# A change to a kernel

A Trainium2 kernel in raw Bass. Each change is traced through the code before it is run; then its result is given, and at the end why.

## The inputs

From the reference program:

~~~python
D_MODEL = 1024
BATCH = 1
SEQ = 256
DEPTH = 1
DEC_BATCH = 8
DEC_SEQ = 4
PAST_LEN = 2048
PAGE_SIZE = 128
ML_H = 4
ML_DK = 128
ML_DV = 128
ML_W = ML_H * ML_DV
MLSTM_CHUNK = 64
GD_H = 4
GD_DK = 128
GD_DV = 128
GD_W = GD_H * GD_DV
GD_CONV_CH = 2 * GD_H * GD_DK + GD_W
CONV_W = 4
GDN_CHUNK = 64
XA_H = 4
XA_DH = 128
XA_W = XA_H * XA_DH
MEM_LEN = 256
N_GROUPS = 4
EXPERTS_PER_GROUP = 4
N_EXPERTS = N_GROUPS * EXPERTS_PER_GROUP
TOP_K_IN_GROUP = 2
D_EXPERT = 512
EPS = 1e-6
IN_SIZES = (ML_H * ML_DK, ML_H * ML_DK, ML_W, ML_H, ML_H, ML_W,
            GD_CONV_CH, GD_H, GD_H, GD_W,
            XA_W,
            D_MODEL, D_MODEL, D_MODEL)
N_IN = sum(IN_SIZES)
kernel_name = 'hybrid_mlstm_gdn_memxattn_hmoe_step'
~~~

The reference program's inputs, by name, type and shape:

~~~text
x_prompt: float32 [1, 256, 1024]
x_sample: float32 [8, 4, 1024]
mem_prompt: float32 [1, 256, 1024]
cache_mem_k: float32 [1, 8, 256, 4, 128]
cache_mem_v: float32 [1, 8, 256, 4, 128]
state_mlstm_C: float32 [1, 8, 4, 128, 128]
state_mlstm_n: float32 [1, 8, 4, 128]
state_mlstm_m: float32 [1, 8, 4]
state_gdn_S: float32 [1, 8, 4, 128, 128]
state_gdn_conv: float32 [1, 8, 3, 1536]
norm_mix: float32 [1, 1024]
w_in: float32 [1, 1024, 7696]
b_igate: float32 [1, 4]
b_fgate: float32 [1, 4]
mlstm_norm: float32 [1, 512]
conv_w: float32 [1, 4, 1536]
a_log: float32 [1, 4]
dt_bias: float32 [1, 4]
gdn_norm: float32 [1, 128]
mem_norm: float32 [1, 1024]
w_mem_kv: float32 [1, 1024, 1024]
w_br_mlstm: float32 [1, 512, 1024]
w_br_gdn: float32 [1, 512, 1024]
w_br_xattn: float32 [1, 512, 1024]
w_out: float32 [1, 1024, 1024]
norm_ffn: float32 [1, 1024]
w_router_group: float32 [1, 1024, 4]
b_router_group: float32 [1, 4]
w_router_expert: float32 [1, 1024, 16]
b_router_expert: float32 [1, 16]
w_exp_gate: float32 [1, 16, 1024, 512]
w_exp_up: float32 [1, 16, 1024, 512]
w_exp_down: float32 [1, 16, 512, 1024]
final_norm: float32 [1024]
~~~

## The kernel

This version passes the check below. Parts that the changes do not touch are left out, as marked.

~~~python
from contextlib import ExitStack
import numpy as np
import concourse.bass as bass
from concourse import mybir
F32 = mybir.dt.float32
I32 = mybir.dt.int32
ALU = mybir.AluOpType
ACT = mybir.ActivationFunctionType
AX = mybir.AxisListType
D = 1024
KD = D // 128
SEQ, NB, DS = 256, 8, 4
NS = NB * DS
T = SEQ + NS
TILES = [(0, 128), (128, 128), (SEQ, NS)]
# ... lines 16 to 25 left out
G, EG = 4, 4
E = G * EG
SLOTS = 64
EPS = 1e-6
NEG = -1e30
RING, UNIT = 6, 4096
# ... lines 32 to 35 left out
PASSES = -(-T // SLOTS)
# ... lines 37 to 45 left out
C_ID, C_NEGP, C_NEGS, C_LVL = 0, 128, 256, 288
C_SEL = C_LVL + LEVELS * 128
C_BROW = C_SEL + H * 128
C_BCOL = C_BROW + NB * NS
C_IOTA = C_BCOL + NB
C_TRI = C_IOTA + SLOTS
C_FIRST = C_TRI + 128
C_N = C_FIRST + 3 * EG
C_RST = C_N
# ... lines 55 to 61 stand in the diff
    t[:, C_ID:C_ID + 128] = s == l
    t[:, C_NEGP:C_NEGP + 128] = np.where((s // L == l // L) & (s <= l), 0, NEG)
    t[:NS, C_NEGS:C_NEGS + NS] = np.where((s // DS == l // DS) & (s <= l), 0, NEG)[:NS, :NS]
# ... lines 65 to 78 left out
def bc(ap, *shape):
    return ap.to_broadcast(list(shape))
def build(nc, a, out):
    ctx = ExitStack()
    def sb(name, *shape):
        return ctx.enter_context(nc.sbuf_tensor(name, list(shape), F32))
    def sem(name):
        return ctx.enter_context(nc.semaphore(name))
    ring = sb("ring", 128, RING, UNIT)
    cst = sb("cst", 128, C_N)
# ... lines 89 to 94 left out
    PS = ctx.enter_context(nc.psum_tensor("PS", [128, 8, 512], F32))
    ident = cst[:, C_ID:C_ID + 128]
# ... lines 97 to 107 left out
    def place(start, *shape):
        n = int(np.prod(shape[1:]))
        assert start + n <= ARENA, (start, shape)
        v = arena[0:shape[0], start:start + n]
        if len(shape) == 3:
            v = v.rearrange("p (a b) -> p a b", b=shape[2])
        if len(shape) == 4:
            v = v.rearrange("p (a b c) -> p a b c", b=shape[2], c=shape[3])
        return v, start + n
# ... lines 117 to 133 left out
    rst = tiny(128, 3)
    negmax = tiny(128, H)
    psumx = tiny(128, H)
    COL_RS, COL_W, COL_IW, COL_EN, COL_G, COL_B, COL_EG, COL_KD = range(8)
    full = [sem(f"full{b}") for b in range(8)]
    free = [sem(f"free{b}") for b in range(8)]
# ... lines 140 to 150 left out
    def dstep(ins):
        steps["dve"] += 1
        ins.then_inc(dve_step, 1)
        nc.vector.wait_ge(dve_step, steps["dve"])
# ... lines 155 to 158 left out
    S = {}
    def sg(name):
        if name not in S:
            S[name] = sem(name)
        return S[name]
# ... lines 164 to 189 left out
    B0 = p
# ... lines 191 to 195 left out
    M0 = p
# ... lines 197 to 263 left out
    kds = cst[0:NS, C_SEL:C_SEL + W]
    vns = cst[0:NS, C_LVL + 256:C_LVL + 256 + W]
    Ss[0], q = spare(S0_, 128, NB, DH)
    Ss[1], q = spare(q, 128, NB, DH)
    Ss[2], q = spare(0, 128, NB, DH)
    Ss[3], q = spare(q, 128, NB, DH)
    vnb[1], q = spare(q, NS, NB, DH)
    x2, p = place(ARENA - 3 * D, 128, 3, D)
    sid = ctx.enter_context(nc.sbuf_tensor("sid", [128, 6], mybir.dt.uint32))
    xrows = nc.dram_tensor("moe_in", (E * SLOTS, D), F32, kind="Internal").ap()
    zrows = nc.dram_tensor("moe_out", (E * SLOTS, D), F32, kind="Internal").ap()
    hT_flat = hT[:, :, :].rearrange("p a b -> p (a b)")
    PAIR_STEP = B1
    h2p, p = place(B0, 128, 3, D)
    assert p <= PAIR_STEP
    x2T = hT[:, :, :]
    hg, p = place(M0, 128, KD, 4 * SLOTS)
    assert PAIR_STEP + UNIT <= M0 and p <= ARENA - 3 * D
# ... lines 282 to 288 stand in the diff
    actb = brT[0][:, :, :].rearrange("p a b -> p (a b)")[:, 512:1024].rearrange("p (a b) -> p a b", a=2)
    actT = [brT[0][:, :, :].rearrange("p a b -> p (a b)")[:, 256 * j:256 * j + 256] for j in range(2)]
# ... lines 291 to 305 stand in the diff
    rtmp = tiny(128, 3, 4)
    rt1 = tiny(128, 12, 3)
    msk = tiny(128, 3, E)
    not_in = tiny(128, 3, EG)[:, :, 0:2 * FIRST_PAIRS]
    first_rank = tiny(128, 3, EG)[:, :, 0:2 * FIRST_PAIRS]
    rkm = tiny(128, 3, E)
    le4 = tiny(128, 3, E)
# ... lines 313 to 339 left out
    for kind, j, n in (("br", 0, 0), ("gate", 0, 0), ("gate", 0, 1), ("gate", 2, 0), ("br", 2, 0), ("gate", 2, 1),
                       ("gate", 1, 0), ("gate", 1, 1), ("br", 1, 0)):
# ... lines 342 to 354 left out
    def unit(name):
        return ring[:, unit_no[name] % RING0, :]
    GROUP = [("xT", j, (5, 6, 7, 5)[j]) for j in range(4)] + [("gu", e, e % 2) for e in range(4)]
    GROUP += [("aT", e, 2) for e in range(4)] + [("dn", j, 3 + j % 2) for j in range(4)]
    g_uses, g_count = {}, [0] * 8
# ... lines 360 to 368 stand in the diff
                   for s_ in range(8)]
    def pair_no(kind, e, g):
        return 6 * g + G_PAIRS.index(("gu", e) if kind in "gu" else ("d", e // 2))
    def gslot(kind, e, g):
        return PAIR_SLOTS[pair_no(kind, e, g) % NPAIR] + ((kind == "u") if kind in "gu" else e % 2)
    def gunits(s_):
        if s_ < RING:
            return ring[:, s_:s_ + 2, :]
        return arena[:, 0:2 * PAIR_STEP].rearrange("p (a b) -> p a b", a=2)[:, :, 0:UNIT]
    def gunit(kind, e, g):
        s_ = gslot(kind, e, g)
        return ring[:, s_, :] if s_ < RING else arena[:, (s_ - RING) * PAIR_STEP:(s_ - RING) * PAIR_STEP + UNIT]
    def pair_rows(rows, pr_, g):
        r = SLOTS * (EG * g + 2 * pr_)
        return rows[r:r + 2 * SLOTS, :]
    def z_written(pr_, p, g):
        return sg(f"z_out{pr_}"), Z_SIGNALS[pr_] * p + 16 * g
    def gready(kind, e, p, g):
        s_ = gslot(kind, e, g)
        before = slot_before[s_] // RING0 + 1
# ... lines 389 to 395 stand in the diff
    def gtaken(kind, j, p, g):
        b, n = g_order(kind, j, p, g)
        return free[b], n
    def moved(kind, j, p, g):
        b, n = g_order(kind, j, p, g)
        return free[b], n + 1
    def gbank(kind, j):
        return PS[:, g_uses[(kind, j)][0], :]
    def gfull(kind, j):
        return full[g_uses[(kind, j)][0]]
    def gfree(kind, j):
        return free[g_uses[(kind, j)][0]]
# ... lines 408 to 413 left out
    def _(pe):
        def use(name, b):
            uses[name] = (b, count[b])
            if count[b]:
                pe.wait_ge(free[b], count[b])
# ... lines 419 to 434 left out
        pe.transpose(o[:, 0:NV], vrow, ident[0:NV, 0:NV]).then_inc(full[6], 1)
        pe.wait_ge(sg("xin4"), 16)
        turn_rows(4, (2, 3))
        def samples(o, src, chunks, w, done):
# ... lines 439 to 442 left out
            ins.then_inc(done, 1)
# ... lines 444 to 456 left out
        pe.wait_ge(*taken(("xT", 4, 1)))
# ... lines 458 to 485 left out
        pe.wait_ge(*taken(("xT", 2, 1)))
# ... lines 487 to 544 left out
        for t, (t0, n) in enumerate(TILES):
# ... lines 546 to 617 left out
        pe.transpose(o[0:NB * H + H, 0:128], nst, ident).then_inc(full[3], 1)
# ... lines 619 to 645 left out
        for t, (t0, n) in enumerate(TILES):
# ... lines 647 to 710 left out
        pe.transpose(o[:, 0:128], hcs, ident).then_inc(full[7], 1)
# ... lines 712 to 763 left out
        for t, (t0, n) in enumerate(TILES):
# ... lines 765 to 894 left out
        def turn_mixed(t, hf):
# ... lines 896 to 898 left out
            if t == 2:
                pe.transpose(o[:, 0:128], mixs[:, hf, :], ident).then_inc(full[hf], 1)
# ... lines 901 to 906 left out
        for nn in range(2):
# ... lines 908 to 934 left out
        def keep_busy(n):
            pe.wait_ge(free[3], count[3])
# ... lines 937 to 959 left out
        pe.wait_ge(sg("msk"), 1)
        pe.wait_ge(sg("ones"), 1)
        o = use("rank", 2)
        for t, (t0, n) in enumerate(TILES):
# ... lines 964 to 967 left out
        for u, (t0, n) in enumerate(TILES):
# ... lines 969 to 973 left out
        def pick_rows(pr_):
            pe.wait_ge(sg("h2p"), 3)
            pe.wait_ge(sg("pick"), pr_ + 1)
            for hf in range(2):
                pe.wait_ge(*gtaken("xT", 2 * pr_ + hf, 0, 0))
# ... lines 979 to 984 left out
                ins.then_inc(gfull("xT", 2 * pr_ + hf), 1)
        def turn_slots(pr_, p, g):
# ... lines 987 to 989 left out
            pe.wait_ge(*((sg(f"xg{pr_}"), 16 * (3 * p + g)) if g else
                         (sg(f"xf{pr_}"), 16 * (p + (pr_ >= FIRST_PAIRS)))))
            for hf in range(2):
                pe.wait_ge(*gtaken("xT", 2 * pr_ + hf, p, g))
                o = gbank("xT", 2 * pr_ + hf)
                for c in range(4):
                    ins = pe.transpose(o[:, 128 * c:128 * c + 128],
                                       xg[pr_][:, 512 * hf + 128 * c:512 * hf + 128 * c + 128], ident)
                ins.then_inc(gfull("xT", 2 * pr_ + hf), 1)
        def group(p, g):
            if g == 0:
                turn_slots(0, p, 0)
            for e in range(EG):
# ... lines 1003 to 1008 stand in the diff
                    turn_act(0, p, g)
                    turn_act(1, p, g)
                if e == 3 and g < G - 1:
                    turn_slots(1, p, g + 1)
# ... lines 1013 to 1019 stand in the diff
            pe.wait_ge(*gtaken("gu", e, p, g))
            o = gbank("gu", e)
            w = gunits(gslot("g", e, g))
            for k in range(KD):
                if e % 2 == 0 and k % 4 == 0:
                    pe.wait_ge(*moved("xT", e + k // 4, p, g))
# ... lines 1026 to 1030 left out
        def turn_act(e, p, g):
            pe.wait_ge(sg("act"), (4 * p + g) * 4 + (e + 1))
            pe.wait_ge(*gtaken("aT", e, p, g))
            o = gbank("aT", e)
# ... lines 1035 to 1044 stand in the diff
                    for x in range(2):
                        pe.wait_ge(*gready("d", 2 * pr_ + x, p, g))
                pe.wait_ge(*gtaken("dn", 2 * pr_ + nn, p, g))
                o = gbank("dn", 2 * pr_ + nn)
                for c in range(4):
                    hf, cc = c // 2, c % 2
                    for x in range(2):
                        w = gunit("d", 2 * pr_ + x, g)[:, D * c + 512 * nn:D * c + 512 * nn + 512]
                        ins = pe.matmul(o[64 * x:64 * x + 64, :],
                                        actT[2 * pr_ + x][:, 128 * cc + 64 * hf:128 * cc + 64 * hf + 64], w,
                                        start=(c == 0), stop=(c == 3))
                ins.then_inc(gfull("dn", 2 * pr_ + nn), 1)
# ... lines 1057 to 1065 left out
    def _(sp):
# ... lines 1067 to 1069 left out
        sp.dma_start(ident, a["table"][:, C_ID:C_ID + 128]).then_inc(sg("id_in"), 16)
        for j in (3, 4):
            sp.dma_start(xin[:, j, :], a["mem_prompt"][0, 128 * (j - 3):128 * (j - 2), :]).then_inc(sg(f"xin{j}"), 16)
        r = 0
        for x, n in ((a["norm_mix"][0], KD), (a["mem_norm"][0], KD), (a["mlstm_norm"][0], H),
                     (a["gdn_norm"][0], 1), (a["norm_ffn"][0], KD)):
            sp.dma_start(vrow[r:r + n, :], x.rearrange("(r c) -> r c", c=128)).then_inc(sg("vrow_in"), 16)
# ... lines 1077 to 1082 left out
        for j, (t0, n) in enumerate(TILES):
            x = a["x_prompt"][0, t0:t0 + n, :] if j < 2 else a["x_sample"].rearrange("b s d -> (b s) d")
            sp.dma_start(xin[0:n, j, :], x).then_inc(sg(f"xin{j}"), 16)
        load_unit(1, *units[1])
        sp.dma_start(cst[:, C_NEGP:C_N], a["table"][:, C_NEGP:C_N]).then_inc(sg("cst_in"), 16)
# ... lines 1088 to 1092 left out
        def last_reader(q, p):
            g, j = divmod(q, 6)
            kind, e = G_PAIRS[j]
            return gfilled("gu", e, p, g) if kind == "gu" else gfilled("dn", 2 * e + 1, p, g)
        def load_pair(q, p):
            first = isinstance(p, int)
            g, j = divmod(q, 6)
            kind, e = G_PAIRS[j]
            s_ = PAIR_SLOTS[q % NPAIR]
            if q >= NPAIR:
# ... lines 1103 to 1108 stand in the diff
                sp.wait_ge(*filled(("hbT", 2)))
                sp.wait_ge(sg("kv_out"), 32)
            else:
                for x in (s_, s_ + 1):
                    sp.wait_ge(*filled(unit_last[units[slot_before[x]][0]]))
            for kd_, ex in ((("g", e), ("u", e)) if kind == "gu" else (("d", 2 * e), ("d", 2 * e + 1))):
                w = a[{"g": "w_exp_gate", "u": "w_exp_up", "d": "w_exp_down"}[kd_]][0, EG * g + ex]
# ... lines 1116 to 1120 left out
                if q == 6 * G - 1:
                    sp.dma_start(dst[:, :, 0:512], src[:, :, 0:512]).then_inc(sg("d_half"), 16)
                else:
                    sp.dma_start(dst, src).then_inc(ring_full[gslot(kd_, ex, g)], 16)
            if q == NPAIR - 1:
                sp.wait_ge(sg("x_out"), 96 * (p + 1))
                for pr_ in range(FIRST_PAIRS if first else 0, 2):
                    sp.dma_start(xg[pr_], pair_rows(xrows, pr_, 0)).then_inc(sg(f"xf{pr_}"), 16)
            if q == 6 * G - 1:
                for ex in (2, 3):
                    src = a["w_exp_down"][0, EG * g + ex].rearrange("(c p) n -> p c n", p=128)
                    dst = gunit("d", ex, g).rearrange("p (c n) -> p c n", c=4)
                    sp.dma_start(dst[:, :, 512:1024], src[:, :, 512:1024]) \
                        .then_inc(ring_full[gslot("d", ex, g)], 16)
# ... lines 1135 to 1144 stand in the diff
            if n >= RING0:
                sp.wait_ge(*filled(unit_last[units[n - RING0][0]]))
            load_unit(n, name, src)
            if unit_no["gout"] <= n < unit_no["gout"] + 2:
                r = 512 * (n - unit_no["gout"])
                sp.dma_start(xrows[r:r + 512, :].rearrange("(p c) n -> p c n", p=128), bc(zrow, 128, 4, D)) \
                    .then_inc(sg("zeroed"), 16)
        load_pairs(0)
        sp.wait_ge(sg("flag"), 1)
# ... lines 1154 to 1166 stand in the diff
        small_in = sg("small_in")
        for dst, src in ((bias4[:, 0:1], a["b_igate"][0]), (bias4[:, 1:2], a["b_fgate"][0]),
                         (bias4[:, 2:3], a["dt_bias"][0]), (bias4[:, 3:4], a["a_log"][0])):
            pool.dma_start(dst, src.rearrange("(n a) -> n a", a=1)).then_inc(small_in, 16)
        pool.dma_start(brb[:, 0:G], a["b_router_group"][0].partition_broadcast(128)).then_inc(small_in, 16)
        pool.dma_start(brb[:, G:20], a["b_router_expert"][0].partition_broadcast(128)).then_inc(small_in, 16)
        pool.dma_start(rset, a["table"][0:H, C_RST:C_RST + T]).then_inc(small_in, 16)
# ... lines 1174 to 1241 left out
        for t, (t0, n) in enumerate(TILES):
            x = a["x_prompt"][0, t0:t0 + n, :] if t < 2 else a["x_sample"].rearrange("b s d -> (b s) d")
            pool.dma_start(x2[0:n, t, :], x).then_inc(sg("x2_in"), 16)
# ... lines 1245 to 1247 left out
        pool.dma_start(gfin, a["final_norm"].partition_broadcast(128)).then_inc(sg("gfin_in"), 16)
        ticks = [0]
        def waited(p):
            if not isinstance(p, int):
                pool.wait_ge(sg("tick"), POOL_TICKS * (p - 1) + (ticks[0] + 1))
                pool.tensor_tensor(tick, ident[0:1, 0:1], ident[0:1, 0:1], ALU.mult).then_inc(sg("tick"), 1)
                ticks[0] += 1
        def scatter_rows():
            for t, (t0, n) in enumerate(TILES):
                for k in range(2):
# ... lines 1258 to 1271 stand in the diff
        def slots_group(p, g):
            if g == 0:
                pool.wait_ge(sg("x_out"), 96 * (p + 1))
                for pr_ in range(2):
                    pool.wait_ge(*gfilled("xT", 2 * pr_ + 1, p, 0))
                    read_slots(pr_, p, 1)
            for pr_ in range(2):
# ... lines 1279 to 1296 stand in the diff
        pool.wait_ge(sg("sid"), 1)
        scatter_rows()
        for g in range(G):
            slots_group(0, g)
        pool.wait_ge(sg("flag"), 1)
# ... lines 1302 to 1315 stand in the diff
    @block.scalar
    def _(act):
        def run(o, i, f, **kw):
            return act.activation(o, i, f, **kw)
        act.preload_act_table_set("natural_log_exp_and_others")
# ... lines 1321 to 1330 left out
        def copy_out(name, o, i, scale=1.0, wait=True):
            if wait:
                act.wait_ge(*filled(name))
            run(o, i, ACT.Copy, scale=scale).then_inc(freed(name), 1)
        def rows_out(name, t, o, scale, f=ACT.Copy, done=None):
# ... lines 1336 to 1338 left out
            else:
                for c in range(4):
                    ins = run(o[0:NS, t, 128 * c:128 * c + 128], bank_of((name, t))[NS * c:NS * c + NS, 0:128], f,
                              scale=scale)
            ins.then_inc(done or freed((name, t)), 1)
        for name, o in (("kvK", memk), ("kvV", memv)):
            for m in range(2):
                act.wait_ge(*filled((name, m)))
                act.mul(o[:, m, :], bank_of((name, m)), rstd[:, 3 + m:4 + m]).then_inc(freed((name, m)), 1)
# ... lines 1348 to 1352 left out
        run(ROW_B, bank_of("gates")[96:100, 0:T], ACT.Exp, scale=-1.0).then_inc(sg("rowB"), 1)
        act.wait_ge(sg("rowZ"), 1)
        astep(run(ROW_E, ROW_E, ACT.Exp))
        run(ROW_E, ROW_E, ACT.Ln, bias=1.0).then_inc(sg("rowL"), 1)
        for t, (t0, n) in enumerate(TILES):
            rows_out("q", t, q_t, 1.0)
        for t, (t0, n) in enumerate(TILES):
            rows_out("k", t, k_t, QSCALE)
        act.wait_ge(sg("rowX"), 1)
        run(STK_EN, ROW_M, ACT.Exp, scale=-1.0)
# ... lines 1363 to 1365 left out
        run(STK_KD, ROW_KD, ACT.Exp).then_inc(sg("rows"), 1)
        act.preload_act_table_set("exp_and_others")
        for t, (t0, n) in enumerate(TILES):
# ... lines 1369 to 1378 left out
        for t, (t0, n) in enumerate(TILES):
# ... lines 1380 to 1388 left out
            for h in range(H):
                ins = run(dx[0:n, h * n:(h + 1) * n], bank_of(("dl", t))[0:n, h * n:(h + 1) * n], ACT.Exp,
                          bias=cols[0:n, t, COL_RS, h:h + 1])
# ... lines 1392 to 1412 left out
            run(hs4[0:n, 4, :], hs4[0:n, 3, :], ACT.Exp, scale=-0.5).then_inc(sg("ms_r"), 1)
        act.wait_ge(*filled(("haT", 2)))
        run(rowG, ROW_G, ACT.Copy).then_inc(sg("rowG"), 1)
        copy_out("nT", nrow, bank_of("nT")[0:NB * H + H, 0:128])
        act.preload_act_table_set("exp_and_others")
        def gate_out(t):
# ... lines 1419 to 1422 left out
            run(gtmp[:, 0:wd], bank_of(("gout", t))[:, 0:wd], ACT.Tanh, scale=0.5).then_inc(sg("gout_e"), 1)
# ... lines 1424 to 1429 left out
        for t, (t0, n) in enumerate(TILES):
# ... lines 1431 to 1436 left out
        for t, (t0, n) in enumerate(TILES):
# ... lines 1438 to 1446 left out
        for i in range(2):
# ... lines 1448 to 1450 left out
            for h in range(H):
                name = ("xs", i, h // 2)
                ins = run(pr[:, h, :], bank_of(name)[:, MEM * (h % 2):MEM * (h % 2) + MEM], ACT.Exp,
                          bias=negmax[:, h:h + 1], accum_out=psumx[:, h:h + 1])
# ... lines 1455 to 1490 left out
        for t, (t0, n) in enumerate(TILES):
# ... lines 1492 to 1499 left out
            run(hs4[0:n, 2:4, :], hs4[0:n, 0:2, :], ACT.Exp, scale=-0.5).then_inc(sg("gss_r"), 1)
# ... lines 1501 to 1506 left out
            for h in range(H):
                ins = run(dG[0:n, h * n:(h + 1) * n], bank_of(("dG", t))[0:n, h * n:(h + 1) * n], ACT.Exp,
                          bias=cols[0:n, t, COL_G, h:h + 1])
# ... lines 1510 to 1537 left out
            run(hs4[0:n, 7, :], hs4[0:n, 6, :], ACT.Exp, scale=-0.5).then_inc(sg("gs_r"), 1)
# ... lines 1539 to 1541 left out
        for nn in range(2):
# ... lines 1543 to 1547 left out
        def rms_x2(t, n, where):
            astep(run(where[0:n, :], x2[0:n, t, :], ACT.Square, accum_out=rst[0:n, t:t + 1]))
            astep(run(rst[0:n, t:t + 1], rst[0:n, t:t + 1], ACT.Ln, scale=1.0 / D, bias=EPS))
            run(rst[0:n, t:t + 1], rst[0:n, t:t + 1], ACT.Exp, scale=-0.5).then_inc(sg("rst"), 1)
        act.preload_act_table_set("natural_log_exp_and_others")
        for i, t in enumerate((0, 2, 1)):
# ... lines 1554 to 1557 left out
            act.wait_ge(sg("rst"), i + 1)
            act.mul(h2p[0:n, t, :].rearrange("p (c f) -> p f c", c=KD), x2[0:n, t, :].rearrange("p (f c) -> p f c", c=KD),
                    rst[0:n, t:t + 1]).then_inc(sg("h2p"), 1)
        act.wait_ge(sg("lge"), 1)
        run(rtmp, rtmp, ACT.Exp).then_inc(sg("lge_r"), 1)
        act.wait_ge(sg("top"), 1)
        run(rt1[:, 5, :], rt1[:, 4, :], ACT.Exp).then_inc(sg("top_r"), 1)
        act.preload_act_table_set("exp_and_others")
        def group(p, g):
            it = 4 * p + g
            def half_sigmoid(e):
                act.wait_ge(*gfilled("gu", e, p, g))
                act.wait_ge(sg("ea_free"), it * 4 + (e + 1))
                run(ea[:, e % 2, :], gbank("gu", e)[:, 0:256], ACT.Tanh, scale=0.5).then_inc(sg("ea"), 1)
            def act_out(e):
                act.wait_ge(*gfilled("aT", e, p, g))
                if g or not isinstance(p, int):
                    act.wait_ge(*gfilled("dn", 2 * (e // 2) + 1, p, g - 1))
# ... lines 1576 to 1605 stand in the diff
        cp = dve.tensor_copy
        marks = [0]
        def mark(sem_, n=1):
            marks[0] = (marks[0] + 1) % NSCRAP
            dve.memset(scrap[:, marks[0]:marks[0] + 1], 0.0).then_inc(sem_, n)
        dve.wait_ge(*filled("vec"))
        cp(vecT, bank_of("vec")[:, 0:NV]).then_inc(freed("vec"), 1)
        dve.wait_ge(*taken("vec"))
        for j in (3, 4, 0, 1, 2):
            n = NS if j == 2 else 128
            if j == 0:
                for i, (_, m) in enumerate(TILES):
                    dve.wait_ge(sg("rstd"), i + 1)
                    ts(xin[0:m, i, :], xin[0:m, i, :], rstd[0:m, i:i + 1], None, ALU.mult).then_inc(sg("x_norm"), 1)
            for hf in range(2):
# ... lines 1621 to 1623 left out
                dve.wait_ge(*filled(("xT", j, hf)))
                tt(dst, bank_of(("xT", j, hf))[:, 0:4 * n].rearrange("p (c l) -> p c l", c=4),
                   bc(vecT[:, g0:g0 + 4].unsqueeze(2), 128, 4, n), ALU.mult).then_inc(freed(("xT", j, hf)), 1)
# ... lines 1627 to 1635 left out
        stt(ROW_E, ROW_Z, -1.0, ROW_Z, ALU.mult, ALU.min).then_inc(sg("rowZ"), 1)
# ... lines 1637 to 1670 left out
        for t, (t0, n) in enumerate(TILES):
# ... lines 1672 to 1687 left out
        for t, (t0, n) in enumerate(TILES):
# ... lines 1689 to 1697 left out
        for t, (t0, n) in enumerate(TILES):
# ... lines 1699 to 1704 left out
        for t, (t0, n) in enumerate(TILES):
# ... lines 1706 to 1730 left out
        for t, (t0, n) in enumerate(TILES):
# ... lines 1732 to 1739 left out
            cp(qwx[:, 0:H * n], bank_of(("qwT", t))[:, 0:H * n]).then_inc(freed(("qwT", t)), 1)
# ... lines 1741 to 1756 left out
            if t < 2:
# ... lines 1758 to 1763 left out
                if t == 1:
                    cp(nst[:, NB * H:], Cp[:, :, DH]).then_inc(sg("Cp"), 1)
            else:
# ... lines 1767 to 1780 left out
                for h in range(H):
# ... lines 1782 to 1790 left out
                    cp(nst[:, h:NB * H:H], Cs[:, h, :, DH]).then_inc(sg("Cs"), 1)
# ... lines 1792 to 1819 left out
            tt(brT[0][:, :, t0:t0 + n], bank_of(("haT", t))[:, 0:H * n].rearrange("p (h l) -> p h l", h=H),
               bc(vecT[:, V_ML:V_ML + H].unsqueeze(2), 128, H, n), ALU.mult).then_inc(freed(("haT", t)), 1)
# ... lines 1822 to 1861 left out
        for i in range(2):
# ... lines 1863 to 1870 left out
            tt(pr, pr, bc(psumx.unsqueeze(2), 128, H, MEM), ALU.mult).then_inc(sg("pr"), 1)
# ... lines 1872 to 1875 left out
            cp(prT[:, 1, :], bank_of(("prT", i, 1))).then_inc(freed(("prT", i, 1)), 1)
# ... lines 1877 to 1887 left out
        ts(pr[:, 0, :], pr[:, 0, :], psumx[:, 0:1], None, ALU.mult).then_inc(sg("pr"), 1)
# ... lines 1889 to 1901 left out
        def merge_out(j, nn, t):
# ... lines 1903 to 1909 left out
            stt(dst, s, 1.0, o, ALU.add, ALU.mult).then_inc(freed(("mb", j, nn, t)), 1)
# ... lines 1911 to 1926 left out
        def masked_values(h):
            if h >= 2:
                dve.wait_ge(*filled(("So2", h - 2, 1)))
            tt(vnb[h % 2], bc(vns[:, 128 * h:128 * h + 128].unsqueeze(1), NS, NB, DH),
               bc(cst[0:NS, C_BCOL:C_BCOL + NB].unsqueeze(2), NS, NB, DH), ALU.mult).then_inc(sg("vnb"), 1)
# ... lines 1932 to 1942 left out
        for t, (t0, n) in enumerate(TILES):
# ... lines 1944 to 1971 left out
            cp(kbT[:, 0:H * n], bank_of(("kbT", t))[:, 0:H * n]).then_inc(freed(("kbT", t)), 1)
            dve.wait_ge(*filled(("qdT", t)))
            cp(qdT[:, 0:H * n], bank_of(("qdT", t))[:, 0:H * n]).then_inc(freed(("qdT", t)), 1)
# ... lines 1975 to 2060 left out
        for nn in range(2):
# ... lines 2062 to 2073 left out
        def add_out(t, nn):
            name = (("out", nn), t)
            dve.wait_ge(*filled(name))
            if t < 2:
                xx = x2[:, t, 512 * nn:512 * nn + 512]
                ins = tt(xx, xx, bank_of(name), ALU.add)
            else:
                for c in range(4):
                    xx = x2[0:NS, t, 512 * nn + 128 * c:512 * nn + 128 * c + 128]
# ... lines 2083 to 2091 left out
        for t, nn in OUT_ORDER[0:4]:
# ... lines 2093 to 2102 left out
        dve.wait_ge(sg("rst"), 3)
        dve.wait_ge(*filled("lg"))
        for t, (t0, n) in enumerate(TILES):
# ... lines 2106 to 2109 left out
        first = cst[:, C_FIRST:C_FIRST + 3 * EG]
# ... lines 2111 to 2118 left out
        tt(rtmp, LG[:, :, 0:G], w4(rt1[:, 0, :]), ALU.subtract).then_inc(sg("lge"), 1)
# ... lines 2120 to 2128 left out
        tt(rt1[:, 4, :], rt1[:, 2, :], rt1[:, 1, :], ALU.subtract).then_inc(sg("top"), 1)
        dstep(tt(oh2, oh1, oh3, ALU.add))
        tt(by_group(msk), bc(oh2.unsqueeze(2), 128, 3, G, EG), chosen, ALU.mult).then_inc(sg("msk"), 1)
# ... lines 2132 to 2139 left out
        def slot_ids(p, step):
# ... lines 2141 to 2145 left out
            tt(sid[:, :], sidf, past, ALU.add).then_inc(sg("sid"), 1)
        def pass_weights(step):
            for k in range(2):
                ins = ts(w_in_pass.rearrange("p (t k) -> p k t", k=2)[:, k, :],
                         past.rearrange("p (t k) -> p k t", k=2)[:, k, :], 0.0, None, ALU.is_equal)
            step(ins)
            for k in range(2):
# ... lines 2153 to 2158 stand in the diff
        for t, (t0, n) in enumerate(TILES):
            ins = tt(first_rank[0:n, t, :], bank_of("rank")[0:n, E * t:E * t + 2 * FIRST_PAIRS], not_in[0:n, t, :], ALU.add)
        dstep(ins)
        for pr_ in range(FIRST_PAIRS):
            tt(pick[pr_].rearrange("p t (e j) -> p t e j", e=2),
               bc(cst[:, C_IOTA:C_IOTA + SLOTS].unsqueeze(1).unsqueeze(1), 128, 3, 2, SLOTS),
               bc(first_rank[:, :, 2 * pr_:2 * pr_ + 2].unsqueeze(3), 128, 3, 2, SLOTS), ALU.is_equal) \
                .then_inc(sg("pick"), 1)
        for t, (t0, n) in enumerate(TILES):
# ... lines 2168 to 2173 left out
        cp(flag[0:1, 0:1], rt1[0:1, 11, 0:1]).then_inc(sg("flag"), 1)
        mark(freed("rank"), 1)
        dve.wait_ge(sg("lge_r"), 1)
        dstep(dve.tensor_reduce(rt1[:, 3, :], rtmp, AX.X, ALU.add))
        dstep(dve.reciprocal(rt1[:, 3, :], rt1[:, 3, :]))
        dve.wait_ge(sg("top_r"), 1)
        dstep(ts(rt1[:, 6, :], rt1[:, 5, :], 1.0, None, ALU.add))
        dstep(dve.reciprocal(rt1[:, 6, :], rt1[:, 6, :]))
        dstep(tt(rt1[:, 6, :], rt1[:, 6, :], rt1[:, 3, :], ALU.mult))
# ... lines 2183 to 2208 stand in the diff
                stt(ee, ee, 1.0, gbank("gu", e)[:, 0:256], ALU.add, ALU.mult).then_inc(sg("silu"), 1)
                dve.wait_ge(sg("silu"), it * 4 + (e + 1))
                if e >= 2:
                    dve.wait_ge(*gfilled("aT", e - 2, p, g))
                stt(ab, ee, 0.5, gbank("gu", e)[:, 256:512], ALU.mult, ALU.mult).then_inc(sg("act"), 1)
                dve.wait_ge(sg("act"), it * 4 + (e + 1))
                mark(gfree("gu", e), 1)
                mark(sg("ea_free"), 1)
                if e == 0 and g == 0:
# ... lines 2218 to 2230 stand in the diff
            with dve.Fori(1, PASSES) as p:
                done = [0]
                def pass_step(ins):
# ... lines 2234 to 2260 stand in the diff
         ("C_p", (1, 1, H, DH, DH)), ("n_p", (1, 1, H, DH)), ("m_p", (1, 1, H)), ("S_p", (1, 1, H, DH, DH)),
         ("conv_p", (1, 1, HIST, CCH)),
         ("C_s", (1, NB, H, DH, DH)), ("n_s", (1, NB, H, DH)), ("m_s", (1, NB, H)), ("S_s", (1, NB, H, DH, DH)),
# ... lines 2264 to 2280 left out
~~~

## The check

Each version is built for the chip and then run in the instruction-level simulator with its race detector on. The run must end, and the outputs must be finite and agree with the reference within bounds. A version can fail by a data race, a semaphore race, a deadlock, NaN or inf, wrong values, a read of memory that it has not written, or a refusal by the build. The simulator fills memory that was never written with NaN and refuses most reads of bytes that still belong to an earlier tile.

## Change 1, to the kernel above

~~~diff
--- before.py
+++ after.py
@@ -55,7 +55,7 @@
 C_Z = C_RST + T
 C_ALL = C_Z + D
 NONE = 4096.0
-PASS_STEPS, POOL_TICKS = 13, 15
+PASS_STEPS, POOL_TICKS = 15, 16
 def constants():
     t = np.zeros((128, C_ALL), np.float32)
     s, l = np.arange(128)[:, None], np.arange(128)[None, :]
@@ -282,7 +282,13 @@
     xg0, p = place(UNIT, 128, D)
     assert p <= B0
     xg = [xg0, hT_flat[:, 0:D]]
-    gat = ring[:, 0:2, :].rearrange("p a b -> p (a b)")[:, 0:6 * D].rearrange("p (t k n) -> p t k n", t=3, k=2)
+    turned_w = [place(UNIT + D + T * j, 128, T)[0] for j in range(2)]
+    assert UNIT + D + 2 * T <= B0
+    last_w = [hT_flat[:, 2 * D:2 * D + EG * SLOTS], place(B0 + 3 * D, 128, EG * SLOTS)[0],
+              place(PAIR_STEP + UNIT, NS, EG * SLOTS)[0]]
+    assert B0 + 3 * D + EG * SLOTS <= PAIR_STEP and PAIR_STEP + UNIT + EG * SLOTS <= M0
+    yrows = ring[:, 4:6, :].rearrange("p a b -> p (a b)")[:, 0:3 * D].rearrange("p (t n) -> p t n", t=3)
+    scaled = [xg[0][:, 0:512], xg[0][:, 512:1024], xg[1][:, 0:512]]
     gfin = cst[:, C_LVL + 512:C_LVL + 512 + D]
     assert C_LVL + 512 + D <= C_BCOL
     outp = [hT_flat[:, D:2 * D], brT[2][:, :, :].rearrange("p a b -> p (a b)")[:, 0:D]]
@@ -291,15 +297,19 @@
     actT += [cst[:, C_LVL + 256 * j:C_LVL + 256 * j + 256] for j in range(2)]
     OUT_ORDER = ((0, 0), (0, 1), (2, 0), (2, 1), (1, 0), (1, 1))
     LAST_ORDER = (2, 0, 1)
+    act_junk = actb.rearrange("p a b -> p (a b)")
     route = brT[1][:, :, :].rearrange("p a b -> p (a b)")
     sel = route[:, 0:6 * E].rearrange("p (t k e) -> p t k e", t=3, k=2)
     prod = route[:, 6 * E:12 * E].rearrange("p (t k e) -> p t k e", t=3, k=2)
-    slot0, rank2, past, sidf, w_in_pass = (route[:, 12 * E + 8 * j:12 * E + 8 * j + 6] for j in range(5))
+    slot0, rank2, past, sidf, w_in_pass, w_low = (route[:, 12 * E + 8 * j:12 * E + 8 * j + 6] for j in range(6))
     ea = route[:, 256:768].rearrange("p (a b) -> p a b", a=2)
     FIRST_PAIRS = 2
     pick = [route[:, 768:768 + 6 * SLOTS].rearrange("p (t n) -> p t n", t=3),
             place(UNIT + D, 128, 3, 2 * SLOTS)[0]][0:FIRST_PAIRS]
     LG = tiny(128, 3, 20)
+    half_ss, half_bias, half_ss2 = (LG[:, :, j] for j in range(3))
+    last_cmb = LG[:, :, 4:8]
+    last_rank = LG[:, :, 8:12]
     oh = tiny(128, 3, 4)
     oh1 = tiny(128, 3, 4)
     oh2 = tiny(128, 3, 4)
@@ -360,9 +370,15 @@
     for kind, j, b in GROUP:
         g_uses[(kind, j)] = (b, g_count[b])
         g_count[b] += 1
+    LAST = [("pT", 0, 5), ("pT", 1, 6), (("y", 0), 0, 7), (("y", 0), 1, 5), (("y", 0), 2, 6),
+            (("y", 1), 0, 0), (("y", 1), 1, 1), (("y", 1), 2, 2)]
+    l_uses, l_count = {}, [0] * 8
+    for kind, j, b in LAST:
+        l_uses[(kind, j)] = (b, l_count[b])
+        l_count[b] += 1
     g_base = [0] * 8
     G_PAIRS = [("gu", 0), ("gu", 1), ("gu", 2), ("gu", 3), ("d", 0), ("d", 1)]
-    Z_SIGNALS = (16 * G, 16 * (G - 1))
+    Z_SIGNALS = (16 * (G - 1), 16 * (G - 1))
     PAIR_SLOTS = [6, 4, 2, 0]
     NPAIR = len(PAIR_SLOTS)
     slot_before = [max((n for n in range(NU) if n % RING0 == s_), default=-1) if s_ < RING0 else -1
@@ -389,7 +405,25 @@
         return ring_full[s_], p * (16 * 6 * G // NPAIR) + 16 * (before + pair_no(kind, e, g) // NPAIR + 1)
     def g_order(kind, j, p, g):
         b, n = g_uses[(kind, j)]
-        return b, (4 * p + g) * g_count[b] + (g_base[b] + n)
+        return b, p * (4 * g_count[b] + l_count[b]) + (g * g_count[b] + g_base[b] + n)
+    def l_order(kind, j, p):
+        b, n = l_uses[(kind, j)]
+        return b, p * (4 * g_count[b] + l_count[b]) + (4 * g_count[b] + g_base[b] + n)
+    def lfilled(kind, j, p):
+        b, n = l_order(kind, j, p)
+        return full[b], n + 1
+    def ltaken(kind, j, p):
+        b, n = l_order(kind, j, p)
+        return free[b], n
+    def lmoved(kind, j, p):
+        b, n = l_order(kind, j, p)
+        return free[b], n + 1
+    def lbank(kind, j):
+        return PS[:, l_uses[(kind, j)][0], :]
+    def lfull(kind, j):
+        return full[l_uses[(kind, j)][0]]
+    def lfree(kind, j):
+        return free[l_uses[(kind, j)][0]]
     def gfilled(kind, j, p, g):
         b, n = g_order(kind, j, p, g)
         return full[b], n + 1
@@ -1003,6 +1037,8 @@
                 gate_up(e, p, g)
                 if e == 1 and g == 0:
                     turn_slots(1, p, 0)
+                if e == 0 and g == G - 1:
+                    turn_weights(p)
                 if e == 1 and g < G - 1:
                     turn_slots(0, p, g + 1)
                 if e == 2:
@@ -1013,7 +1049,35 @@
             turn_act(2, p, g)
             down(0, p, g)
             turn_act(3, p, g)
-            down(1, p, g)
+            if g < G - 1:
+                down(1, p, g)
+                return
+            for nn in range(2):
+                to_tokens(0, nn, p)
+            for nn in range(2):
+                down(1, p, g, (nn,))
+                to_tokens(1, nn, p)
+        def turn_weights(p):
+            pe.wait_ge(sg("last_w"), p + 1)
+            for pr_ in range(2):
+                pe.wait_ge(*ltaken("pT", pr_, p))
+                o = lbank("pT", pr_)
+                for t, (t0, n) in enumerate(TILES):
+                    ins = pe.transpose(o[:, t0:t0 + n], last_w[t][0:n, 128 * pr_:128 * pr_ + 128], ident[0:n, 0:n])
+                ins.then_inc(lfull("pT", pr_), 1)
+        def to_tokens(pr_, nn, p):
+            pe.wait_ge(*lmoved("pT", pr_, p))
+            pe.wait_ge(*moved("dn", 2 * pr_ + nn, p, G - 1))
+            if (pr_, nn) == (1, 1):
+                pe.wait_ge(sg("dn_half"), p + 1)
+            for t in LAST_ORDER:
+                t0, n = TILES[t]
+                if pr_ == 0:
+                    pe.wait_ge(*ltaken(("y", nn), t, p))
+                ins = pe.matmul(lbank(("y", nn), t)[0:n, :], turned_w[pr_][:, t0:t0 + n],
+                                outp[pr_][:, 512 * nn:512 * nn + 512], start=(pr_ == 0), stop=(pr_ == 1))
+                if pr_:
+                    ins.then_inc(lfull(("y", nn), t), 1)
         def gate_up(e, p, g):
             pe.wait_ge(*gready("g", e, p, g))
             pe.wait_ge(*gready("u", e, p, g))
@@ -1035,10 +1099,10 @@
             for c in range(2):
                 ins = pe.transpose(o[:, 128 * c:128 * c + 128], actb[:, e % 2, 128 * c:128 * c + 128], ident)
             ins.then_inc(gfull("aT", e), 1)
-        def down(pr_, p, g):
+        def down(pr_, p, g, halves=(0, 1)):
             for e in (2 * pr_, 2 * pr_ + 1):
                 pe.wait_ge(*moved("aT", e, p, g))
-            for nn in range(2):
+            for nn in halves:
                 if (g, pr_, nn) == (G - 1, 1, 0):
                     pe.wait_ge(sg("d_half"), 32 * (p + 1))
                 else:
@@ -1103,6 +1167,9 @@
                 sp.wait_ge(*last_reader(q - NPAIR, p))
             elif not first:
                 sp.wait_ge(*last_reader(q - NPAIR + 6 * G, p - 1))
+                if s_ == 4:
+                    sp.wait_ge(sg("y"), 3 * p)
+                    sp.wait_ge(sg("y_first"), 3 * p)
             elif s_ == 4:
                 sp.wait_ge(sg("Ss_out"), 16 * H)
             elif s_ == 6:
@@ -1135,10 +1202,6 @@
         def load_pairs(p):
             for q in range(1 if isinstance(p, int) else 0, 6 * G):
                 load_pair(q, p)
-            for nn in range(2):
-                sp.wait_ge(*moved("dn", 2 + nn, p, G - 1))
-                sp.dma_start(pair_rows(zrows, 1, G - 1)[:, 512 * nn:512 * nn + 512],
-                             outp[1][:, 512 * nn:512 * nn + 512]).then_inc(sg("z_last"), 16)
         for n, (name, src) in enumerate(units[2:], 2):
             if n == NU - 1:
                 load_pair(0, 0)
@@ -1154,13 +1217,15 @@
         most = sp.value_load(flag[0:1, 0:1], min_val=0, max_val=T)
         with sp.If(most > SLOTS):
             with sp.Fori(1, PASSES) as p:
-                sp.wait_ge(sg("added"), p)
                 load_pairs(p)
+            sp.wait_ge(sg("y"), 3 * PASSES)
+            sp.wait_ge(sg("y_first"), 3 * PASSES)
         for i, t in enumerate(LAST_ORDER):
             t0, n = TILES[t]
             y = out["y_prompt"][0, t0:t0 + n, :] if t < 2 else out["y_sample"].rearrange("b s d -> (b s) d")
             sp.wait_ge(sg("y"), i + 1)
-            sp.dma_start(y, x2[0:n, t, :]).then_inc(sg("y_out"), 16)
+            sp.wait_ge(sg("y_first"), i + 1)
+            sp.dma_start(y, yrows[0:n, t, :]).then_inc(sg("y_out"), 16)
         sp.wait_ge(sg("y_out"), 48)
     @block.gpsimd
     def _(pool):
@@ -1258,14 +1323,19 @@
                     pool.indirect_dma_start(xrows, bass.IndirectOffsetOnAxis(sid[0:n, 2 * t + k:2 * t + k + 1], 0),
                                             h2p[0:n, t, :], None, bounds_check=E * SLOTS - 1, oob_is_err=False) \
                         .then_inc(sg("x_out"), 16)
-        def gather_rows(signal):
-            for t in LAST_ORDER:
+        def gather_rows(p):
+            for pr_ in range(2):
+                pool.wait_ge(*gfilled("xT", 2 * pr_ + 1, p, G - 1))
+            for i, t in enumerate(LAST_ORDER):
                 n = TILES[t][1]
+                if i or not isinstance(p, int):
+                    pool.wait_ge(sg("rows_added"), 3 * p + i)
+                waited(p)
                 for k in range(2):
-                    pool.indirect_dma_start(gat[0:n, t, k, :], None, zrows,
+                    pool.indirect_dma_start(xg[k][0:n, :], None, zrows,
                                             bass.IndirectOffsetOnAxis(sid[0:n, 2 * t + k:2 * t + k + 1], 0),
-                                            bounds_check=E * SLOTS - 1, oob_is_err=False) \
-                        .then_inc(sg(f"{signal}{t}"), 16)
+                                            bounds_check=(E - EG) * SLOTS - 1, oob_is_err=False) \
+                        .then_inc(sg("rows_in"), 16)
         def read_slots(pr_, p, g):
             waited(p)
             pool.dma_start(xg[pr_], pair_rows(xrows, pr_, g)).then_inc(sg(f"xg{pr_}"), 16)
@@ -1279,18 +1349,16 @@
                 if g + 2 < G:
                     pool.wait_ge(*gfilled("xT", 2 * pr_ + 1, p, g + 1))
                     read_slots(pr_, p, g + 2)
+            if g == G - 1:
+                for pr_ in range(2):
+                    pool.wait_ge(sg(f"z_out{pr_}"), Z_SIGNALS[pr_] * (p + 1))
+                gather_rows(p)
+                return
             for pr_ in range(2):
-                if (g, pr_) == (G - 1, 1):
-                    continue
                 for nn in range(2):
                     pool.wait_ge(*moved("dn", 2 * pr_ + nn, p, g))
                 waited(p)
                 pool.dma_start(pair_rows(zrows, pr_, g), outp[pr_]).then_inc(sg(f"z_out{pr_}"), 16)
-            if g == G - 1:
-                for pr_ in range(2):
-                    pool.wait_ge(sg(f"z_out{pr_}"), Z_SIGNALS[pr_] * (p + 1))
-                pool.wait_ge(sg("z_last"), 32 * (p + 1))
-                waited(p)
         pool.memset(tick, 0.0).then_inc(sg("tick"), 1)
         pool.wait_ge(sg("zeroed"), 32)
         pool.wait_ge(sg("h2p"), 3)
@@ -1302,14 +1370,12 @@
         most = pool.value_load(flag[0:1, 0:1], min_val=0, max_val=T)
         with pool.If(most > SLOTS):
             with pool.Fori(1, PASSES) as p:
-                gather_rows("gat")
                 pool.wait_ge(sg("sid"), p + 1)
                 waited(p)
                 scatter_rows()
                 for g in range(G):
                     slots_group(p, g)
                 assert ticks[0] == POOL_TICKS
-        gather_rows("last")
         for s, n in (("Ss_out", 16 * H), ("kv_out", 32), ("memk_out", 32), ("m_out", 32), ("n_out", 32), ("tail_out", 32),
                      ("gfin_in", 16), ("wr_in", 32)):
             pool.wait_ge(sg(s), n)
@@ -1576,30 +1642,66 @@
                 run(actT[e], gbank("aT", e)[:, 0:256], ACT.Copy).then_inc(gfree("aT", e), 1)
             def down_out(pr_):
                 act.wait_ge(*gfilled("dn", 2 * pr_, p, g))
-                if g or not isinstance(p, int):
+                if g:
                     act.wait_ge(*z_written(pr_, p, g))
+                elif not isinstance(p, int):
+                    act.wait_ge(*lfilled(("y", 0), LAST_ORDER[-1], p - 1))
                 run(outp[pr_][:, 0:512], gbank("dn", 2 * pr_), ACT.Copy).then_inc(gfree("dn", 2 * pr_), 1)
+            def weights_out(pr_):
+                act.wait_ge(*lfilled("pT", pr_, p))
+                run(turned_w[pr_], lbank("pT", pr_)[:, 0:T], ACT.Copy).then_inc(lfree("pT", pr_), 1)
+            def norm(i, t):
+                n = TILES[t][1]
+                act.wait_ge(*lmoved(("y", 1), t, p))
+                run(act_junk[0:n, :], x2[0:n, t, 512:1024], ACT.Square, accum_out=half_ss2[0:n, t:t + 1]) \
+                    .then_inc(sg("norm_step"), 1)
+                act.wait_ge(sg("norm_step"), 6 * p + (2 * i + 1))
+                act.wait_ge(sg("half_bias"), p + 1)
+                run(rst[0:n, t:t + 1], half_ss2[0:n, t:t + 1], ACT.Ln, scale=1.0 / D, bias=half_bias[0:n, t:t + 1]) \
+                    .then_inc(sg("norm_step"), 1)
+                act.wait_ge(sg("norm_step"), 6 * p + (2 * i + 2))
+                run(rst[0:n, t:t + 1], rst[0:n, t:t + 1], ACT.Exp, scale=-0.5).then_inc(sg("last_rst"), 1)
+            def first_out(t, done):
+                n = TILES[t][1]
+                act.wait_ge(sg("last_rst"), 3 * p + done)
+                act.wait_ge(sg("scaled"), 3 * p + done)
+                act.mul(yrows[0:n, t, 0:512], scaled[t][0:n, :], rst[0:n, t:t + 1]).then_inc(sg("y_first"), 1)
             for e in range(3):
                 half_sigmoid(e)
+                if e == 0 and g == G - 1:
+                    weights_out(0)
+                    weights_out(1)
             act_out(0)
             act_out(1)
             half_sigmoid(3)
+            if g == G - 1:
+                act.preload_act_table_set("natural_log_exp_and_others")
             act_out(2)
             down_out(0)
             act_out(3)
             down_out(1)
+            if g == G - 1:
+                for t in LAST_ORDER:
+                    n = TILES[t][1]
+                    act.wait_ge(*lmoved(("y", 0), t, p))
+                    ins = run(act_junk[0:n, :], x2[0:n, t, 0:512], ACT.Square, accum_out=half_ss[0:n, t:t + 1])
+                    ins.then_inc(sg("half_ss"), 1)
+                act.wait_ge(*gfilled("dn", 3, p, g))
+                run(outp[1][:, 512:768], gbank("dn", 3)[:, 0:256], ACT.Copy).then_inc(sg("dn_half"), 1)
+                for i, t in enumerate(LAST_ORDER):
+                    norm(i, t)
+                    if i:
+                        first_out(LAST_ORDER[i - 1], i)
+                first_out(LAST_ORDER[2], 3)
         for g in range(G):
             group(0, g)
         act.wait_ge(sg("flag"), 1)
         most = act.value_load(flag[0:1, 0:1], min_val=0, max_val=T)
         with act.If(most > SLOTS):
             with act.Fori(1, PASSES) as p:
+                act.preload_act_table_set("exp_and_others")
                 for g in range(G):
                     group(p, g)
-        act.preload_act_table_set("natural_log_exp_and_others")
-        for i, t in enumerate(LAST_ORDER):
-            act.wait_ge(sg("x3"), i + 1)
-            rms_x2(t, TILES[t][1], xg[0])
     @block.vector
     def _(dve):
         tt, ts, stt = dve.tensor_tensor, dve.tensor_scalar, dve.scalar_tensor_tensor
@@ -2153,6 +2255,7 @@
                 ins = tt(w_in_pass.rearrange("p (t k) -> p k t", k=2)[:, k, :],
                          w_in_pass.rearrange("p (t k) -> p k t", k=2)[:, k, :], rt1[:, 6 + k, :], ALU.mult)
             step(ins)
+            step(stt(w_low, slot0, float((E - EG) * SLOTS), w_in_pass, ALU.is_lt, ALU.mult))
         dstep(dve.memset(first_rank, 0.0))
         dstep(ts(not_in, msk[:, :, 0:2 * FIRST_PAIRS], 0.0, NONE, ALU.is_equal, ALU.mult))
         dve.wait_ge(*filled("rank"))
@@ -2183,26 +2286,52 @@
         dstep(tt(rt1[:, 7, :], rt1[:, 6, :], rt1[:, 5, :], ALU.mult))
         pass_weights(dstep)
         mark(sg("ea_free"), 2)
-        def add_rows(t, signal, p, step):
+        def last_choices():
+            by_choice = rt1[:, 6:8, :].rearrange("p k t -> p t k")
+            last_sel = sel[:, :, :, E - EG:E]
+            lp = prod[:, :, :, 0:EG]
+            dstep(tt(lp, last_sel, bc(by_choice.unsqueeze(3), 128, 3, 2, EG), ALU.mult))
+            dstep(tt(last_cmb, lp[:, :, 0, :], lp[:, :, 1, :], ALU.add))
+            dstep(ts(last_rank, msk[:, :, E - EG:E], 0.0, NONE, ALU.is_equal, ALU.mult))
+            dstep(tt(last_rank, last_rank, rkm[:, :, E - EG:E], ALU.add))
+        def last_weights():
+            for t, (t0, n) in enumerate(TILES):
+                for e in range(EG):
+                    ins = ts(last_w[t][0:n, SLOTS * e:SLOTS * e + SLOTS], cst[0:n, C_IOTA:C_IOTA + SLOTS],
+                             last_rank[0:n, t, e:e + 1], last_cmb[0:n, t, e:e + 1], ALU.is_equal, ALU.mult)
+            ins.then_inc(sg("last_w"), 1)
+        def add_rows(i, p, step):
+            t = LAST_ORDER[i]
             n = TILES[t][1]
-            dve.wait_ge(sg(f"{signal}{t}"), 32 * p)
+            dve.wait_ge(sg("rows_in"), 96 * p + 32 * (i + 1))
             xx = x2[0:n, t, :]
-            step(stt(xx, gat[0:n, t, 0, :], w_in_pass[0:n, 2 * t:2 * t + 1], xx, ALU.mult, ALU.add))
-            ins = stt(xx, gat[0:n, t, 1, :], w_in_pass[0:n, 2 * t + 1:2 * t + 2], xx, ALU.mult, ALU.add)
-            if signal == "last":
-                ins.then_inc(sg("x3"), 1)
-            else:
-                step(ins)
+            for k in range(2):
+                step(stt(xx, xg[k][0:n, :], w_low[0:n, 2 * t + k:2 * t + k + 1], xx, ALU.mult, ALU.add))
+            mark(sg("rows_added"), 1)
+        def add_tokens(t, nn, p):
+            n = TILES[t][1]
+            xx = x2[0:n, t, 512 * nn:512 * nn + 512]
+            dve.wait_ge(*lfilled(("y", nn), t, p))
+            tt(xx, xx, lbank(("y", nn), t)[0:n, :], ALU.add).then_inc(lfree(("y", nn), t), 1)
+        def scale_first(t, p):
+            n = TILES[t][1]
+            dve.wait_ge(*lmoved(("y", 0), t, p))
+            tt(scaled[t][0:n, :], x2[0:n, t, 0:512], gfin[0:n, 0:512], ALU.mult).then_inc(sg("scaled"), 1)
         def slots_out(pr_, p, g):
             for hf in range(2):
                 j = 2 * pr_ + hf
                 dve.wait_ge(*gfilled("xT", j, p, g))
                 tt(hg[:, 4 * hf:4 * hf + 4, 128 * pr_:128 * pr_ + 128], gbank("xT", j).rearrange("p (c l) -> p c l", c=4),
                    bc(gffn[:, 4 * hf:4 * hf + 4].unsqueeze(2), 128, 4, 128), ALU.mult).then_inc(gfree("xT", j), 1)
-        def group(p, g):
+        def group(p, g, step):
             it = 4 * p + g
             if g == 0:
                 slots_out(0, p, 0)
+            if g == 1:
+                if isinstance(p, int):
+                    last_choices()
+                    dve.wait_ge(sg("gfin_in"), 16)
+                last_weights()
             for e in range(EG):
                 ee, ab = ea[:, e % 2, :], actb[:, e % 2, :]
                 dve.wait_ge(sg("ea"), it * 4 + (e + 1))
@@ -2218,13 +2347,32 @@
                     slots_out(1, p, 0)
                 if e % 2 and g < G - 1:
                     slots_out(e // 2, p, g + 1)
+                if e and g == G - 1:
+                    add_rows(e - 1, p, step)
             for pr_ in range(2):
+                if (g, pr_) == (G - 1, 1):
+                    for t in LAST_ORDER:
+                        add_tokens(t, 0, p)
+                    scale_first(LAST_ORDER[0], p)
                 dve.wait_ge(*gfilled("dn", 2 * pr_ + 1, p, g))
-                if g or not isinstance(p, int):
+                if g:
                     dve.wait_ge(*z_written(pr_, p, g))
-                cp(outp[pr_][:, 512:1024], gbank("dn", 2 * pr_ + 1)).then_inc(gfree("dn", 2 * pr_ + 1), 1)
+                c0 = 256 if (g, pr_) == (G - 1, 1) else 0
+                cp(outp[pr_][:, 512 + c0:1024], gbank("dn", 2 * pr_ + 1)[:, c0:512]).then_inc(gfree("dn", 2 * pr_ + 1), 1)
+            if g == G - 1:
+                for t in LAST_ORDER[1:]:
+                    scale_first(t, p)
+                dve.wait_ge(sg("half_ss"), 3 * p + 3)
+                ts(half_bias, half_ss, 1.0 / D, EPS, ALU.mult, ALU.add).then_inc(sg("half_bias"), 1)
+                for t in LAST_ORDER:
+                    add_tokens(t, 1, p)
+                for i, t in enumerate(LAST_ORDER):
+                    n = TILES[t][1]
+                    dve.wait_ge(sg("last_rst"), 3 * p + (i + 1))
+                    stt(yrows[0:n, t, 512:1024], x2[0:n, t, 512:1024], rst[0:n, t:t + 1], gfin[0:n, 512:1024],
+                        ALU.mult, ALU.mult).then_inc(sg("y"), 1)
         for g in range(G):
-            group(0, g)
+            group(0, g, dstep)
         dve.wait_ge(sg("flag"), 1)
         most = dve.value_load(flag[0:1, 0:1], min_val=0, max_val=T)
         with dve.If(most > SLOTS):
@@ -2234,27 +2382,13 @@
                     done[0] += 1
                     ins.then_inc(sg("pass_step"), 1)
                     dve.wait_ge(sg("pass_step"), PASS_STEPS * (p - 1) + done[0])
-                for t in LAST_ORDER:
-                    add_rows(t, "gat", p, pass_step)
-                mark(sg("added"), 1)
                 pass_step(ts(rank2, rank2, -float(SLOTS), None, ALU.add))
+                pass_step(ts(last_rank, last_rank, -float(SLOTS), None, ALU.add))
                 slot_ids(p, pass_step)
                 pass_weights(pass_step)
+                for g in range(G):
+                    group(p, g, pass_step)
                 assert done[0] == PASS_STEPS
-                for g in range(G):
-                    group(p, g)
-        def final_norm(t):
-            n = TILES[t][1]
-            dve.wait_ge(sg("rst"), 4 + LAST_ORDER.index(t))
-            stt(x2[0:n, t, :], x2[0:n, t, :], rst[0:n, t:t + 1], gfin[0:n, :], ALU.mult, ALU.mult) \
-                .then_inc(sg("y"), 1)
-        add_rows(2, "last", 1, dstep)
-        add_rows(0, "last", 1, dstep)
-        dve.wait_ge(sg("gfin_in"), 16)
-        final_norm(2)
-        add_rows(1, "last", 1, dstep)
-        final_norm(0)
-        final_norm(1)
     ctx.close()
 _OUTS = [("y_prompt", (1, SEQ, D)), ("y_sample", (NB, DS, D)),
          ("mem_k", (1, 1, MEM, H, DH)), ("mem_v", (1, 1, MEM, H, DH)),
~~~

### Trace

1. Hunks in order.
- Constants: PASS_STEPS 13→15, POOL_TICKS 15→16.
- Buffers: `gat` goes. `turned_w`, `last_w`, `yrows` (ring unit 4) and `scaled` (in `xg`) come. `act_junk` is all of `actb`; `w_low` joins `route`; `half_*`, `last_cmb`, `last_rank` lie in `LG`.
- `LAST`: pT on banks 5, 6; y0 on 7, 5, 6; y1 on 0, 1, 2. Z_SIGNALS becomes (48, 48), and `g_order` gains `l_count`.
- PE: `turn_weights`, `to_tokens`, `down` in halves. SP: slot 4 waits, no `z_last`, output from `yrows`. Pool: gathers into `xg` inside group 3. ACT: `weights_out`, split norm, `dn_half`. DVE: `last_choices`, `last_weights`, `add_rows`, `add_tokens`, `scale_first`, final scaling in each pass.

2. Are the step counts right? Old passes: 6 for `add_rows`, 1 for rank2, so 6 for `slot_ids` plus `pass_weights`. New: 1+1+6+1 (`w_low`)+6 = 15. Pool old: 1+6+7+1 = 15; new: 1 scatter, 6 reads, 6 z writes, 3 gathers = 16. Both asserts hold.

3. Do places fit? `hT_flat[:, 2*D:2*D+256]` ends at 2304 = 8·288, exactly the row. `w_low` ends at 192+46 = 238, below `ea` at 256. `turned_w` covers `pick[1]`, whose PE reads precede group 3. `last_w` places are bounded by the asserts. Their older users are mostly left out.

4. Bank counts. Bank 5 has two group uses and two last uses, so a pass advances by 4·2+2 = 10. In pass 0, pT0 waits for base+8, and y0 of tile 1 waits for base+9. Group 3's xT work is issued in group 2, so pT comes after it. Bank 0 has 8+1, bank 2 has 16+1. `act_out` with g-1 = -1 uses banks 3, 4, where `l_count` is 0, so the previous pass's group 3 is named correctly.

5. Does PE deadlock? Order: `to_tokens(0,0)`, `(0,1)`, `down(1,(0,))`, `to_tokens(1,0)`, `down(1,(1,))`, `to_tokens(1,1)`. The first pair needs ACT and DVE copies of dn0 and dn1. `(1,0)` needs dn2 from ACT. DVE then adds y0, ACT squares, and ACT makes `dn_half`; DVE frees dn3 before waiting for `half_ss`. `(1,1)` follows. No cycle appears.

6. Gather. Pool waits for z_out 48(p+1) and for xT1, xT3 of group 3, then overwrites `xg`. For i=1 it waits `rows_added` 3p+1, for i=2 3p+2, and in pass p for i=0 3p. DVE waits 96p+32(i+1), always a full set of two DMAs. Rows past 767 are skipped, and `w_low` is zero for them if `slot0` is the expert's base (its lines are left out). The stale rows in `xg` are finite.

7. Weights: `last_w` column 64e+s matches `outp[pr_]` row 64x+s after the transpose. NONE stays at 4096-64·4, far above 63. y matmuls are K=128, M=n, N=512, with start at pair 0 and stop at pair 1, each in its own bank.

8. `yrows` against weights: slot 4 last holds q=21, gu3 of group 3. The next pass loads q=1 only after y and y_first reach 3p. The same waits precede q=3's load into `xg`, which protects `scaled`. After the loop SP waits 3·PASSES, so the output DMAs read final rows.

9. `outp` reuse: at g=3 both copies wait for z_written = 48p+48. At g=0 of a later pass ACT waits for y0 of the last tile; DVE already waited for all y1 groups.

10. Norm: `half_bias` = ss/D+EPS, then Ln(ss2/D+bias) and Exp(-0.5). norm_step counts 6p+1 to 6p+6. The Ln table set is loaded before, and Tanh's set again in the pass. Values agree.

11. Who reads bank 4 at dn3? ACT: `run(outp[1][:, 512:768], gbank("dn", 3)[:, 0:256], ACT.Copy)` after `gfilled("dn", 3, p, g)`. DVE: `cp(... gbank("dn", 2 * pr_ + 1)[:, c0:512])` after the same count. Neither waits for the other. By the Trainium skill's PSUM page, ScalarE and VectorE reads of one bank and quadrant collide even at disjoint columns. ACT must first finish three squares waiting on DVE's y0 adds, which may put either first; no semaphore orders them. The destinations are disjoint and PE waits for both. This is an unordered bank access, though reads alone may not count for a byte-level detector.

12. What orders writes to `act_junk`? In `norm` each Square follows a norm_step wait or the DVE chain from half_ss. In the first loop, tile 2 writes rows 0:32, tile 0 writes rows 0:128, tile 1 rows 0:128. Between them stands only `act.wait_ge(*lmoved(("y", 0), t, p))`, raised by DVE's add, which waits for PE and not for the preceding Square. `half_ss` is incremented but ACT does not wait on it. So overlapping writes rest on ACT's queue order alone. The skill's FIFO statement for ScalarE concerns the queue; its VectorE page shows that same-engine order is not completion. The old code wrapped its Square in `astep`. Elsewhere `mark` rotates its scrap column, and `waited` waits before rewriting `tick`, both guards on plain rewrites.

13. Remaining: `last_rank` and `rkm` rest on left-out lines for the exact rank form. LG was read whole by `rtmp`, so its unused rows hold data.

14. Weighing: counts, banks, slots and values close. Two places stay unordered, on the straight path of pass 0: the `act_junk` rewrites and the shared read of bank 4. The first is met earlier. Neither is certain to be reported, since one is a same-engine rewrite and the other read against read. The forecast is a race report, by a small margin over a pass.

Verdict before the run: it fails with a data race (chance of passing: 45 in 100).

### Result

The version failed with a data race.

~~~text
RaceCondition: Single-core race (core 0)
WRITE(brT0) without proper synchronization with prior op WRITE(brT0) which is Activation instruction #305, but this WRITE is only synchronized with Activation instructions through #304.
Prior Instruction I-5582 : ACT Activation wait:S[free6]>=31 out=[dt.float32@brT0_set+512:[[1152, 32], [1, 512]], dt.float32@small_set+1099:[[1620, 32], [20, 1]]] in=[dt.float32@arena_set+18032:[[19056, 32], [1, 512]], 0, 1, 0] func=ActivationFunctionType.Square  update:S[half_ss]++1
Current Instruction I-5584 : ACT Activation wait:S[free7]>=41 out=[dt.float32@brT0_set+512:[[1152, 128], [1, 512]], dt.float32@small_set+1059:[[1620, 128], [20, 1]]] in=[dt.float32@arena_set+15984:[[19056, 128], [1, 512]], 0, 1, 0] func=ActivationFunctionType.Square  update:S[half_ss]++1
~~~

## Trying a fix

Step 12 found it: I-5582 is tile 2's Square, I-5584 tile 0's, both writing act_junk at brT0 column 512. The free7 wait carries only DVE's add. Each later Square must wait for its predecessor's half_ss count; tile 1's has the same slip.

~~~diff
--- before.py
+++ after.py
@@ -1682,6 +1682,8 @@
             down_out(1)
             if g == G - 1:
-                for t in LAST_ORDER:
+                for i, t in enumerate(LAST_ORDER):
                     n = TILES[t][1]
+                    if i:
+                        act.wait_ge(sg("half_ss"), 3 * p + i)
                     act.wait_ge(*lmoved(("y", 0), t, p))
                     ins = run(act_junk[0:n, :], x2[0:n, t, 0:512], ACT.Square, accum_out=half_ss[0:n, t:t + 1])
~~~

Each pass raises half_ss three times, so 3p+1 and 3p+2 mean that the preceding Square has completed. The waits name earlier ACT work only and add no cycle. The first Square in norm is already ordered through DVE's half_ss wait and its add; later ones through norm_step. The step counts stay. Risk remains in later passes and in the shared bank 4 read of step 11, which this patch leaves as it is. A pass is likelier. Chance of passing: 77 in 100.

The patched version failed with a data race.

~~~text
PsumBankConflict: PSUM bank conflict (core 0): DVE READ(PS) and the earlier Activation READ(PS) both use PSUM bank 4, partitions 0-31, and nothing orders them: the earlier instruction is Activation instruction #308 and engine DVE is only synchronized with Activation instructions through #304. Two engines may not access one 2048-byte PSUM bank within the same 32-partition quadrant at the same time, reads included and whether or not their bytes overlap (here partitions 0-127 on Activation and 0-127 on DVE): the bank is one single-ported RAM per partition and the hardware does not arbitrate. On trn2 the NEFF runs to completion and NRT reports TRAINIUM_NC_ERROR_TYPE_PSUM_COLLISION (NRT_EXEC_COMPLETED_WITH_ERR, code 1004), a colliding read can return corrupted data and a colliding Activation or DVE write is mostly dropped; measured for every pairing of a PE write, an Activation read or write and a DVE read or write in one block, clean across quadrants and across banks. Order the two with a semaphore wait, or put them on different banks. (neuron-cc's scheduler fences such pairs, in a pass 
~~~

### A second try, on top of the first

The first fault is gone; the run now shows another that it hid, step 11's shared read. Activation #308 comes after the Squares #305 to #307: it is the `dn_half` copy of columns 0:256 of `gbank("dn", 3)`, bank 4. DVE's `cp` with `c0 = 256` reads columns 256:512 after the same `gfilled` count, knowing Activation only through #304. Disjoint columns do not help, as the Trainium skill's PSUM page states. The change set it off by splitting this copy between two engines. The message is cut after its advice to wait on a semaphore. DVE must wait for `dn_half` at p+1. Placed there, `gfree("dn", 3)` also means that both reads are over; with ACT second it would not. The `gu` banks already have such an order through `ea`.

~~~diff
--- before.py
+++ after.py
@@ -2361,4 +2361,6 @@
                     dve.wait_ge(*z_written(pr_, p, g))
                 c0 = 256 if (g, pr_) == (G - 1, 1) else 0
+                if c0:
+                    dve.wait_ge(sg("dn_half"), p + 1)
                 cp(outp[pr_][:, 512 + c0:1024], gbank("dn", 2 * pr_ + 1)[:, c0:512]).then_inc(gfree("dn", 2 * pr_ + 1), 1)
             if g == G - 1:
~~~

ACT raises `dn_half` once a pass, so p+1 means that its bank 4 read has ended. Before it, ACT needs the three y0 adds, which DVE issues earlier, and dn3 from PE, which needs nothing of this copy. So no cycle appears, and no step count moves. The next increment comes a pass later, behind DVE's final scaling. Later code, the output rows and the repeated passes have not yet been reached by the detector, so another fault may remain. Chance of passing: 80 in 100.

The patched version passed the check.

The run confirms that both waits together satisfy the check; on a chip the version was not run. The patch cures both faults. It gives up the overlap of the `dn` 3 half copies, though the split stays. `pe.wait_ge(sg("dn_half"), p + 1)` could now go: `gfree("dn", 3)` already implies it. The result does not show whether the `most > SLOTS` loop ran.

## Why change 1 failed

Before the change, `rms_x2` wrapped its Square in `astep`. The second rule is that two engines' reads of one bank and quadrant need an order. Formerly DVE's `cp` alone read `dn` 3. By the second message a chip can meet this collision; the next paragraph is about the two Squares.

On a chip this pair is likely harmless. The printed code never reads the junk, so whichever write lands last changes no result. The accumulators are separate columns.

The trace in hindsight. The forecast was right. Step 12 decided it, and step 11 named the second fault.

Step 13 is false in "LG was read whole by `rtmp`": the line reads `LG[:, :, 0:G]`, 4 of 20 columns. Those still cover `half_ss`, so its conclusion stands. Step 4 is wrong in a detail: `act_out` waits on `gfilled("dn", 2 * (e // 2) + 1, p, g - 1)`, which is `dn` 1 or 3, and both lie on bank 4, not on banks 3 and 4. `l_count` is 0 there, so its conclusion stands too.

Step 14's doubts are settled: an unordered same-engine rewrite on ACT is reported, and so is unordered read against read by two engines in one bank and the same 32-partition quadrant.

Steps 3, 6 and 13 leaned on left-out lines.

To carry over. When two engines access one PSUM bank within the same 32-partition quadrant, as in a copy split between them, order them or use different banks, even if both only read and their columns differ.
